# A change to a kernel

A Trainium2 kernel in Tile. Each change is traced through the code before it is run; then its result is given, and at the end why.

## The inputs

From the reference program:

~~~python
D_MODEL = 1024
BATCH = 1
SEQ = 1024
DEPTH = 2
N_A_LAYERS = DEPTH // 2
N_B_LAYERS = DEPTH - N_A_LAYERS
RET_HEADS = 4
RET_QK_DIM = 256
RET_V_DIM = 512
RET_WIDTH = RET_HEADS * RET_V_DIM
RET_QK_WIDTH = RET_HEADS * RET_QK_DIM
RET_CHUNK = 128
ROPE_BASE = 10000.0
SB_HEADS = 8
SB_QK_DIM = 128
SB_V_DIM = 256
SB_QK_WIDTH = SB_HEADS * SB_QK_DIM
SB_WIDTH = SB_HEADS * SB_V_DIM
SB_BLOCK = 128
EPS = 1e-6
kernel_name = "yoco_retention_stickbreaking_hybrid"
_drawn_inputs = setup_inputs
def setup_inputs(seed: int = 0) -> dict:
    key = jax.random.key(seed)
    ks = jax.random.split(key, 12)
    d = D_MODEL
    ret_in_cols = 2 * RET_QK_WIDTH + 2 * RET_WIDTH
    sb_in_cols = SB_QK_WIDTH + SB_WIDTH
    kv_cols = SB_QK_WIDTH + SB_WIDTH
    def gain(k, shape):
        return 1.0 + 0.02 * jax.random.normal(k, shape, jnp.float32)
    def dense(k, shape, fan_in):
        return jax.random.normal(k, shape, jnp.float32) * (fan_in ** -0.5)
    return {
        "x": jax.random.normal(ks[0], (BATCH, SEQ, d), jnp.float32),
        "ret_norm_pre": gain(ks[1], (N_A_LAYERS, d)),
        "ret_w_in": dense(ks[2], (N_A_LAYERS, d, ret_in_cols), d),
        "ret_w_out": dense(ks[3], (N_A_LAYERS, RET_WIDTH, d), RET_WIDTH),
        "ret_norm_post": gain(ks[4], (N_A_LAYERS, d)),
        "kv_norm": gain(ks[5], (d,)),
        "w_kv": dense(ks[6], (d, kv_cols), d),
        "sb_norm_pre": gain(ks[7], (N_B_LAYERS, d)),
        "sb_w_in": dense(ks[8], (N_B_LAYERS, d, sb_in_cols), d),
        "sb_w_out": dense(ks[9], (N_B_LAYERS, SB_WIDTH, d), SB_WIDTH),
        "sb_norm_post": gain(ks[10], (N_B_LAYERS, d)),
    }
def setup_inputs(seed=0):
    import zlib
    import numpy as np
    out = dict(_drawn_inputs(seed))
    spreads = {}
    factors = {'ret_norm_post': 3.309, 'kv_norm': 4.223, 'sb_norm_pre': 4.375, 'sb_norm_post': 5.052}
    for name, (base, spread) in spreads.items():
        noise = np.random.default_rng([zlib.crc32(name.encode()), seed]).standard_normal(out[name].shape)
        drawn = base * np.exp(spread * noise) if base else spread * noise
        out[name] = __import__('jax').numpy.asarray(drawn.astype(out[name].dtype))
    for name, factor in factors.items():
        out[name] = (out[name] * factor).astype(out[name].dtype)
    return out
~~~

## The kernel

This version passes the check below. Parts that the changes do not touch are left out, as marked.

~~~python
import math
from contextlib import ExitStack
import numpy as np
import concourse.bass as bass
import concourse.tile as tile
from concourse import mybir
from concourse._compat import with_exitstack
F32 = mybir.dt.float32
F32R = mybir.dt.float32r
AF = mybir.ActivationFunctionType
ALU = mybir.AluOpType
D = 1024
SEQ = 1024
HT = 512
NH = 4
QK = 256
VD = 512
NPAIR = 4
# ... lines 19 to 21 left out
LEAD = 2
QSCALE = 1.0 / math.sqrt(128.0)
G_PRE, G_POST, G_KV, G_SB, G_SBPOST = range(5)
# ... lines 25 to 37 left out
    def __init__(self, pool, shape, dt, name, tag=None, bufs=None, psum=False, dram=False):
        self.pool, self.shape, self.dt, self.name, self.tag, self.bufs = pool, list(shape), dt, name, tag, bufs
        self.psum, self.dram = psum, dram
        self.real, self.log, self.users, self.left = None, [], 0, 0
        self.at = None
        n = math.prod(self.shape[1:])
        self.grain = 64 if n > 64 else 1
        self.view = View(self, (), np.arange(n, dtype=np.int32).reshape([1] + self.shape[1:]))
    def ap(self):
        if self.real is None:
            kw = dict(tag=self.tag, bufs=self.bufs) if self.bufs else {}
            self.real = self.pool.tile(self.shape, self.dt, name=self.name, **kw)
        return self.real
class View:
    def __init__(self, tile, chain, cells):
        self.tile, self.chain, self.cells = tile, chain, cells
# ... lines 54 to 89 left out
    def ap(self):
        x = self.tile.ap()
        for name, a, kw in self.chain:
            x = x[a[0]] if name == "__getitem__" else getattr(x, name)(*a, **kw)
        return x
# ... lines 95 to 112 left out
    def __init__(self, nc):
        self.nc, self.ops, self.last_weights, self.placed = nc, [], None, set()
        for e, name in enumerate(ENGINES):
            setattr(self, name, Engine(self, e, name))
    def tile(self, pool, shape, dt, name, tag=None, **kw):
        t = Tile(pool, shape, dt, name, tag=tag, **kw)
        if tag is None or tag not in self.placed:
            self.placed.add(tag)
            t.ap()
        return t.view
    def add(self, engine, method, args, kw):
        o = Op()
        o.i, o.engine, o.method, o.args, o.kw = len(self.ops), engine, method, args, kw
# ... lines 126 to 150 left out
        small = sum(1 for x in ins[1:] if x.size() <= 4 < n)
# ... lines 152 to 197 left out
    def __init__(self, rec, e, name):
        self._rec, self._e, self._name = rec, e, name
    def __getattr__(self, method):
        return lambda *a, **kw: self._rec.add(self._e, method, a, kw)
def in_turn_of_buffers(ops):
# ... lines 203 to 206 left out
    live, placed, put, waiting = {}, [None] * len(ops), [], []
# ... lines 208 to 237 left out
class Plan:
# ... lines 239 to 255 left out
        for seq in self.turn.values():
# ... lines 257 to 263 left out
        late = [0.0] * len(self.ops)
# ... lines 265 to 273 left out
    def run(self, late, look=True):
# ... lines 275 to 286 left out
        ahead = {tag: list(seq) for tag, seq in self.turn.items()}
        left = {t: len(u) for t, u in self.users.items()}
        last = dict.fromkeys(self.users, 0.0)
# ... lines 290 to 293 left out
        order = []
# ... lines 295 to 387 left out
    def best(self, rounds=3):
# ... lines 389 to 395 left out
        for _ in range(rounds):
            late = self.limits(when, t + 9000.0)
            order, start, end = self.run(late)
# ... lines 399 to 406 left out
def trunk(ctx, tc, xT, wts, gains, trig, ident_in, cols, grow_in, out):
    nc = rec = Recorder(tc.nc)
    sb = ctx.enter_context(tc.tile_pool(name="sb", bufs=1))
    ps = ctx.enter_context(tc.tile_pool(name="ps", bufs=1, space=bass.MemoryType.PSUM))
    dr = ctx.enter_context(tc.tile_pool(name="dr", bufs=1, space=bass.MemoryType.DRAM))
    BUFS = dict(b=28, f=25, w=7, small=24, col=8, ma=2, mb=2, z=2, o=2)
    GROUP = dict(xh="b", v="b", A="b", AT="b", S="b", ko="b", sgn="b", sc0="b", sc1="b", sc2="f", sc3="f", raw="b", wraw="f", f2="f",
                 sg="f", vo="f", tab="f", acc="f", qk="w", oT="w", whl="w", op="w", on="w")
    cnt = [0]
    def S(tag, shape, dt=F32):
        cnt[0] += 1
        group = GROUP.get(tag, tag)
        return rec.tile(sb, [128] + list(shape), dt, f"{tag}{cnt[0]}", tag=group, bufs=BUFS[group])
    def PS(tag):
        cnt[0] += 1
        return rec.tile(ps, [128, 512], F32, f"p{tag}{cnt[0]}", tag=tag, bufs=BUFS[tag], psum=True)
    def DRAM(name, dt):
        return rec.tile(dr, [128, 1024], dt, name, dram=True)
# ... lines 425 to 428 left out
    def dma(dst, src, eng=nc.sync):
        eng.dma_start(dst.bitcast(F32), src.bitcast(F32))
    V, A_, G, MM = nc.vector, nc.scalar, nc.gpsimd, nc.tensor.matmul
# ... lines 432 to 441 left out
    onesr = rec.tile(sb, [128, 128], F32R, "onesr")
    ones = rec.tile(sb, [128, 128], F32, "ones")
    V.memset(ones[:], 1.0)
    V.tensor_copy(onesr[:], ones[:])
    rouse = PS("z")
    for _ in range(8):
        MM(rouse[:].rearrange("p (a b) -> p a b", a=4), onesr[:], onesr[:].unsqueeze(1).broadcast_to([128, 4, 128]), start=True, stop=True)
    banks4 = ("ma", "ma", "mb", "mb")
    def late_constants():
        dma(ident[:], ident_in)
        dma(cc[:], cols)
        V.tensor_scalar(ncc[:], cc[:, 0:16], -1.0, None, ALU.mult)
# ... lines 454 to 468 stand in the diff
        MM(p, lh, rl, start=False, stop=False, **kw)
        MM(p, ll, rh, start=False, stop=stop, **kw)
    class Chunks(list):
        def __init__(self, chunks, pre=None):
            super().__init__(chunks)
            self.pre = pre
        def __getitem__(self, i):
            x = super().__getitem__(i)
            return Chunks(x, None if i.start else self.pre) if isinstance(i, slice) else x
        def __add__(self, other):
            turn = self[-2]
            def both():
                other.pre()
                turn()
            return Chunks(list(self)[:-2] + [both, self[-1]] + list(other), self.pre)
    def ahead(n, make):
        box = {}
        def get(u):
            if u < n and u not in box:
# ... lines 488 to 603 stand in the diff
            if nxt and nxt.pre and i == len(main) - 2:
                nxt.pre()
            m()
            for k, (steps, lead, tail) in enumerate(sides):
                n = len(main) - lead - tail
                upto = min(len(steps), len(steps) * max(0, i + 1 - lead) // n)
                while done[k] < upto:
                    steps[done[k]]()
                    done[k] += 1
    def sumsq(acc, src, c, eng):
        if not acc:
            acc.append(S("acc", [512]))
            A_.activation(acc[0][:], src, AF.Square)
        else:
            t = S("f2", [512])
            A_.activation(t[:], src, AF.Square)
            eng.tensor_tensor(acc[0][:], acc[0][:], t[:], ALU.add)
    def rstd_col(acc):
        p = PS("z")
        for b in range(4):
            MM(p[:, b:b + 1], acc[:, 128 * b:128 * b + 128], ones[:, 0:1], start=True, stop=True)
        ms = S("small", [4])
        V.tensor_scalar(ms[:], p[:, 0:4], 1.0 / D, EPS, ALU.mult, ALU.add)
        col = S("col", [4])
        G.tensor_tensor(col[:], ms[:], mhalf[:, 0:4], ALU.pow)
        return col
    def diag(col):
        d = hl("sgn")
        for b in range(4):
            n = slice(128 * b, 128 * b + 128)
            V.tensor_scalar(d[:, 0, n], ident[:], col[:, b:b + 1], None, ALU.mult)
            V.scalar_tensor_tensor(d[:, 1, n], ident[:], col[:, b:b + 1], f32(d[:, 0, n]), ALU.mult, ALU.subtract)
        return d
# ... lines 637 to 649 left out
    def keep_row(d):
        p = PS("z")
        for l in range(2):
            MM(p[:], onesr[:], d[:, l, :], start=l == 0, stop=l == 1)
        row = S("acc", [512])
        A_.activation(row[:], p[:], AF.Copy)
        return row
    def split(dst, src, scale=None):
        if scale is None:
            A_.activation(dst[0], src, AF.Copy)
            V.tensor_tensor(dst[1], src, f32(dst[0]), ALU.subtract)
        else:
            A_.activation(dst[0], src, AF.Copy, scale=scale)
            V.scalar_tensor_tensor(dst[1], src, scale, f32(dst[0]), ALU.mult, ALU.subtract)
# ... lines 664 to 670 stand in the diff
    aqk_d = [[[rec.tile(dr, [128, 512], F32, f"aqk{t}{h}{n}", dram=True) for n in range(4)] for h in range(NH)] for t in range(2)]
# ... lines 672 to 677 stand in the diff
    def a_prep():
        X = Ctx()
        X.op = {n: [None] * 4 for n in range(1, 8)}
        X.u = {7: [None] * 4, 2: [None] * 4}
        X.raw = [[None] * 4, [None] * 4]
        X.acc, X.col, X.d, X.row = [None, None], [None, None], [None, None], [None, None]
        X.cos, X.sin, X.big = [None, None], [None, None], {}
        def tables():
            for t in range(2):
                X.cos[t], X.sin[t] = S("tab", [512]), S("tab", [512])
                dma(X.cos[t][:], trig[0, :, HT * t:HT * t + HT])
                dma(X.sin[t][:], trig[1, :, HT * t:HT * t + HT])
        def hi_lo(x, src, scale=None):
# ... lines 691 to 695 left out
        def load(t, i, parts=(1, 0)):
            if X.raw[t][i] is None:
                X.raw[t][i] = S("S", [2, 512])
            raw = X.raw[t][i]
            for c in parts:
                k = 128 * (i + 4 * c)
                for o, w in ((0, 128), (128, 384)) if t and i == 0 and c else ((0, 512),):
                    dma(raw[:, c, o:o + w], xT[k:k + 128, HT * t + o:HT * t + o + w])
# ... lines 704 to 729 left out
        def col(t):
# ... lines 731 to 733 left out
        def row(t):
            X.row[t] = keep_row(X.d[t])
# ... lines 736 to 768 left out
        X.load, X.unnormed, X.squares, X.tables = load, unnormed, squares, tables
        X.stat = [[lambda f=f, t=t: f(t) for f in (col, dia, row)] for t in range(2)]
        X.late = [lambda f=f, i=i: f(i) for f in (op56, op34, op27) for i in range(4)]
        X.op1 = [lambda i=i: op1(i) for i in range(4)]
        return X
    def rope(x1, x2, cos, sin):
        t1, t2, t3, t4 = [S("f2", [512]) for _ in range(4)]
# ... lines 776 to 782 left out
    class AHead:
        def __init__(self, t, h):
            self.t, self.h = t, h
# ... lines 786 to 803 left out
        def scores(self):
# ... lines 805 to 816 left out
            def score(jb):
# ... lines 818 to 824 left out
                G.affine_select(s[:, :, 0:128], f32(s[:, :, 0:128]), [[0, 2], [1, 128]], ALU.is_ge, 0.0,
                                base=0, channel_multiplier=-1)
# ... lines 827 to 830 left out
        def mix(self):
# ... lines 832 to 857 left out
            def o(ib):
# ... lines 859 to 863 left out
                blocks = range(ib + 1) if self.t or ib < 3 else (3,)
# ... lines 865 to 883 left out
            late = []
# ... lines 885 to 891 left out
            def first():
# ... lines 893 to 901 left out
        def gate(self):
            box = {}
            def step(ib):
# ... lines 905 to 907 left out
                V.tensor_tensor(on, on, self.sg[ib][:], ALU.mult)
                pt = PS("z")
                il = slice(128 * ib, 128 * ib + 128)
                for e in range(4):
                    nc.tensor.transpose(pt[:, 128 * e:128 * e + 128], on[:, 128 * e:128 * e + 128], ident[:])
                A_.activation(o[:, :, il], pt[:].rearrange("p (e n) -> p e n", e=4), AF.Copy)
                if ib == 3:
# ... lines 915 to 923 stand in the diff
        def pieces(self, x):
            return x[:, 0, :], x[:, 1, :]
        def weights(self, n, i):
            def load(j, half):
                raw = S("raw", [1024])
                dma(raw[:], wts[self.base + 8 * j + 4 * half + i])
                return raw
            def plus(a, b):
                V.tensor_tensor(a[:], a[:], b[:], ALU.add)
                return a
            w = S("whl", [2, 1024], F32R)
            if n in (1, 2, 4):
                a = load(*{1: (0, 0), 2: (0, 1), 4: (1, 1)}[n])
            elif n == 7:
                a = plus(load(1, 0), load(0, 0))
            elif n == 6:
                a = self.s[i]
            elif n == 5:
                a = self.s[i] = plus(load(1, 0), load(1, 1))
            else:
                a = plus(self.s[i], load(0, 0))
                a = plus(load(0, 1), a)
            split(self.pieces(w), a[:])
            return w
# ... lines 948 to 954 stand in the diff
                a = load(*{1: (1, 0), 2: (1, 1), 3: (0, 1)}[n])
            elif n in (5, 7):
                a, b = (load(1, 0), load(0, 0)) if n == 5 else (load(0, 1), load(0, 0))
                V.tensor_tensor(a[:], a[:], b[:], ALU.subtract)
                if n == 5:
                    self.x[i] = a
            else:
                a, b = self.x[i], load(0, 1) if n == 6 else load(1, 1)
# ... lines 963 to 970 stand in the diff
                k[n, b] = S("f2", [512])
                A_.activation(k[n, b][:], p[:], AF.Copy)
            elif n == 6:
                u, y = S("f2", [512]), self.y(0, 0, b)
                V.tensor_tensor(u[:], p[:], k[1, b][:], ALU.add)
                V.tensor_tensor(y, u[:], k[3, b][:], ALU.add)
                k[6, b] = u
                self.put(0, 0, b, y)
            elif n == 7:
                u, y = k[6, b], self.y(0, 1, b)
                V.tensor_tensor(u[:], p[:], u[:], ALU.add)
                V.scalar_tensor_tensor(y, u[:], -1.0, k[5, b][:], ALU.mult, ALU.subtract)
                self.put(0, 1, b, y)
            elif n == 4:
                y = self.y(1, 1, b)
                V.scalar_tensor_tensor(y, p[:], -1.0, k[6, b][:], ALU.mult, ALU.subtract)
                self.put(1, 1, b, y)
            else:
# ... lines 989 to 998 stand in the diff
                self.get(at)
                self.get(at + 1)
                if i == 0 and n != 3:
                    self.banks[n] = [PS(tag) for tag in banks4]
            w, x = self.get(at)
            banks = self.banks[5 if n == 3 else n]
# ... lines 1005 to 1011 stand in the diff
        def chunks(self, *which):
            first = self.units.index((which[0], 0))
            return Chunks([lambda n=n, i=i, kk=kk: self.chunk(n, i, kk) for n in which for i in range(4) for kk in range(2)],
                          lambda: self.get(first))
    def a_post(t, acc, hold):
        box = {}
        def stat1():
            box["col"] = rstd_col(acc[0])
        def stat2():
            box["d"] = short_row(box["col"]) if t else diag(box["col"])
        def row():
            box["rows"] = psum_row(box["d"]) if t else keep_row(box["d"])
            box["acc"] = S("acc", [512])
        def load(k):
            y, raw = box[k] = hold[k % 4][:, k // 4], S("tab", [512])
            dma(raw[:], xT[128 * k:128 * k + 128, HT * t:HT * t + HT])
        def add(k):
            c2, c = divmod(k, 2)
            y, raw = box[k]
            V.scalar_tensor_tensor(y[:], y[:], gcol(G_POST, k), box["rows"][:], ALU.mult, ALU.mult)
            V.tensor_tensor(y[:], y[:], raw[:], ALU.add)
            dma(h_d[t][c2][:, 512 * c:512 * c + 512], y[:])
# ... lines 1034 to 1039 left out
                V.tensor_tensor(box["acc"][:], box["acc"][:], raw[:], ALU.add)
# ... lines 1041 to 1043 left out
    def in_turn(n, lead, load, add, square=None):
# ... lines 1045 to 1056 left out
    def pair(k):
        if k % 3 == 2:
            return S("tab", [512]), S("tab", [512])
        x = S("S", [2, 512])
        return x[:, 0], x[:, 1]
    def c_stats(t):
        box = {}
        def dia():
            box["d"] = short_row(colh[t]) if t else diag(colh[t])
        def row():
            rowh[t] = psum_row(box["d"]) if t else keep_row(box["d"])
        return [dia, row]
    def h_rows(t, i, hold):
        raw = hold[t][i]
        V.tensor_tensor(raw[:], raw[:], rowh[t][:].unsqueeze(1).broadcast_to([128, 2, 512]), ALU.mult)
        return raw
    def c_prep(hold):
        X = Ctx()
        X.op = {n: [None] * 4 for n in range(1, 8)}
        X.raw = [None] * 4
        X.big = {}
# ... lines 1078 to 1086 left out
        def early(i, c):
# ... lines 1088 to 1090 left out
        def rows(i):
            a, b = X.raw[i], h_rows(1, i, hold)
            t6 = S("f2", [512])
            V.tensor_tensor(a[:, 0], a[:, 0], b[:, 0], ALU.subtract)
            V.scalar_tensor_tensor(t6[:], a[:, 0], -1.0, b[:, 1], ALU.mult, ALU.subtract)
            V.scalar_tensor_tensor(a[:, 1], t6[:], -1.0, a[:, 1], ALU.mult, ALU.subtract)
            hi_lo(6, i, t6[:])
            X.raw[i] = a, b
# ... lines 1099 to 1108 left out
        return X, [lambda i=i: early(i, 1) for i in range(4)], [lambda i=i: early(i, 0) for i in range(4)], \
            [lambda f=f, i=i: f(i) for f in (rows, fives, sevens, rest) for i in range(4)]
    class Group:
        def __init__(self, base, kind, gain, X, banks, order, early=(), keep=True, alone=False):
# ... lines 1113 to 1127 left out
        def left(self, n, i):
# ... lines 1129 to 1134 left out
            def load(j, half, kt):
                raw = S("wraw", [512])
                dma(raw[:], wts[self.base + 4 * j + 2 * half + kt // 2, :, 512 * (kt % 2):512 * (kt % 2) + 512])
                return raw[:]
# ... lines 1139 to 1180 left out
        def put(self, t, j, b, src, sign):
            kind = self.kind
            if self.turned:
                t = 1 - t
            scale = None if sign > 0 else -1.0
# ... lines 1186 to 1192 left out
            elif kind in "KQ":
                h = 4 * j + b
                if kind == "Q":
                    scale = QSCALE * sign
# ... lines 1197 to 1211 left out
        def chunks(self, *which):
            kept, early = self.kept, self.early
# ... lines 1214 to 1220 left out
            def scaled(n, b, x, res=None):
                c = kept[n, b]
                res = res or c
                if self.raw:
                    col = self.X.col[0 if n == 7 else 1][:, b:b + 1]
# ... lines 1226 to 1233 left out
            def done(n, b, p):
# ... lines 1235 to 1267 left out
            def chunk(n, i, kk):
                at = self.units.index((n, i))
# ... lines 1270 to 1280 left out
                banks = self.banks[self.onto.get(n, n)]
                fresh = n in self.starts
                x = (self.X.u if self.raw and n in early else self.X.op)[n][kt]
                if self.base == 0 and n == 2 and kt < 2:
                    cl = slice(512 * kk, 512 * kk + 512)
# ... lines 1286 to 1289 left out
                for b in range(4):
                    p = banks[b]
                    if self.kind[0] in "Vvg":
                        bl, cl = slice(128 * b, 128 * b + 128), slice(512 * kk, 512 * kk + 512)
                        mm3(p[:], x[:, 0, bl], x[:, 1, bl], w[:, 0, cl], w[:, 1, cl], fresh and kt == 0, kt == 3, goes_on=not fresh)
                    else:
                        cl = slice(512 * kk + 128 * b, 512 * kk + 128 * b + 128)
                        mm3(p[:], w[:, 0, cl], w[:, 1, cl], x[:, 0, :], x[:, 1, :], fresh and kt == 0, kt == 3, goes_on=not fresh)
                if kt == 3:
                    for b in range(4):
                        done(n, b, banks[b])
            first, last = self.units.index((which[0], 0)), self.units.index((which[-1], 1))
            return Chunks([lambda n=n, i=i, kk=kk: chunk(n, i, kk) for n in which for i in range(2) for kk in range(2)],
# ... lines 1303 to 1316 stand in the diff
                dma(flat(x), kq_d[self.t][self.pr][n][:])
            if self.t:
                self.ko = hl("ko")
                dma(flat(self.ko), kq_d[0][self.pr][hh][:])
            if hh == 0:
                self.v = []
                for b in range(4):
                    x = S("v", [2, 2, 256], F32R)
                    dma(x[:].rearrange("p h l e -> p (h l e)"), v_d[self.t][self.pr][b][:])
                    self.v.append(x)
        def rows(self, hh):
            box = {}
            def row(tb, part):
# ... lines 1330 to 1332 left out
                K, Q, off = self.kq[hh], self.kq[2 + hh], self.off
# ... lines 1334 to 1353 left out
        def mix(self, hh):
            blocks = ([(0, s) for s in range(4)] if self.t else []) + [(1, s) for s in range(4)]
            nb = len(blocks)
            at, vv = [None] * nb, [None] * nb
            box = {}
            def turn(i):
# ... lines 1360 to 1372 left out
                tl = slice(128 * t0, 512)
                split((at[i][:, 0, tl], at[i][:, 1, tl]), p[:, tl])
            def mul(i):
                own, s = blocks[i]
                tl = slice(128 * s if own else 0, 512)
                if i == 0:
                    box["po"] = [PS("o"), PS("o")]
                    box["g"] = []
                    for e in range(2):
                        g = S("sg", [512])
                        dma(g[:], g_d[self.t][self.pr][2 * hh + e][:])
                        box["g"].append(g)
                vh, vl = vv[i]
                for e in range(2):
                    el = slice(128 * e, 128 * e + 128)
                    mm3(box["po"][e][:, tl], vh[:, el], vl[:, el], at[i][:, 0, tl], at[i][:, 1, tl], i == 0, i == nb - 1)
            def step(i):
                if i < nb:
                    turn(i)
# ... lines 1392 to 1430 stand in the diff
            if tb == 0:
# ... lines 1432 to 1481 stand in the diff
        def go(main, sides=None):
            if pend:
                m, s = pend.pop()
                merge(m, *(s() if s else []), nxt=main)
# ... lines 1486 to 1499 stand in the diff
            def sides():
                x = [(U[k].mix() + U[k].give + U[k].gate(), 0, 0)]
                if k < 7:
                    x.append((U[k + 1].scores(), 0, 0))
                return x
            return sides
        main = groups[0].chunks(2)
        X.load(1, 0, (1,))
        X.unnormed(1, 0)
        main.pre()
# ... lines 1510 to 1522 left out
        go(groups[4].chunks(7), lambda: [(X.late[:4], 0, 0)])
        for at, group in enumerate(groups):
            if at == 0:
                go(group.chunks(*order[0]), lambda: [(X.late[4:], 0, 4)])
            elif at == 5:
                go(group.chunks(1, 2))
                go(group.chunks(6), lambda: [(U[0].scores(), 0, 0)])
                for k, n in enumerate((7, 4, 5, 3)):
                    go(group.chunks(n), unit(k))
            else:
                if at == 2:
# ... lines 1534 to 1540 stand in the diff
        X, load, plain, late = c_prep(hold)
        post0, post1 = a_post(0, acc[0], hold[0]), []
        go(Y.chunks(4), lambda: [(post0[:9], 0, 0)])
# ... lines 1544 to 1592 stand in the diff
        rec.emit(order)
def _shape_constants():
    half = QK // 2
    inv = (np.float32(1.0) / (np.float32(10000.0) ** (np.arange(half, dtype=np.float32) / np.float32(half)))).astype(np.float32)
    ang = (np.arange(SEQ, dtype=np.float32)[None, :] * inv[:, None]).astype(np.float32)
    trig = np.stack([np.cos(ang.astype(np.float64)), np.sin(ang.astype(np.float64))]).astype(np.float32)
    cols = np.zeros((128, 32), np.float64)
    p = np.arange(128, dtype=np.float64)
    for h in range(NH):
        for b in range(4):
            lg = math.log1p(-(2.0 ** (-5.0 - h)))
            t = 128 * b + p
            cols[:, 4 * h + b] = np.exp(-lg * t)
            cols[:, 16 + 4 * h + b] = EPS * 256.0 * np.exp(-2.0 * lg * t)
# ... lines 1607 to 1616 stand in the diff
    from concourse.bass_utils import run_bass_kernel_spmd
    x = np.asarray(x)
    wi, wo = np.asarray(ret_w_in)[0], np.asarray(ret_w_out)[0]
    wk, si, so = np.asarray(w_kv), np.asarray(sb_w_in)[0], np.asarray(sb_w_out)[0]
# ... lines 1621 to 1635 stand in the diff
    ins = {
        "xT": np.ascontiguousarray(x[0].T),
        "wts": np.ascontiguousarray(np.concatenate(units)),
        "gains": np.ascontiguousarray(gains.transpose(2, 0, 1).reshape(128, 40)),
        "trig": trig,
        "ident": ident,
        "cols": cols,
        "grow": np.ascontiguousarray(np.broadcast_to(np.asarray(sb_norm_post).reshape(1, D), (128, D))),
    }
    nc = bacc.Bacc("TRN2", target_bir_lowering=False, num_devices=1, dynamic_dma_scratch_size=1024)
    arrays, args = {}, []
# ... lines 1647 to 1655 stand in the diff
~~~

## The check

Each version is built for the chip and then run in the instruction-level simulator with its race detector on. The run must end, and the outputs must be finite and agree with the reference within bounds. A version can fail by a data race, a semaphore race, a deadlock, NaN or inf, wrong values, a read of memory that it has not written, or a refusal by the build. The simulator fills memory that was never written with NaN and refuses most reads of bytes that still belong to an earlier tile. Tile gives a tile its slot at its first write; tiles of one tag take their slots in the order in which the code first writes them, while other ready work may be reordered; a deadlock over slots is found when the kernel is built.

## Change 1, to the kernel above

~~~diff
--- before.py
+++ after.py
@@ -454,15 +454,6 @@
         V.tensor_copy(identr[:], ident[:])
     def gcol(which, c):
         return gn[:, which * 8 + c:which * 8 + c + 1]
-    def unit(idx, gain=None):
-        w = S("whl", [2, 1024], F32R)
-        for c in range(2):
-            o = 512 * c
-            raw = S("wraw", [512])
-            dma(raw[:], wts[idx, :, o:o + 512])
-            for a, b, g in [(p[0] - o, p[1] - o, p[2]) for p in gain if o <= p[0] < o + 512] if gain else [(0, 512, None)]:
-                split((w[:, 0, o + a:o + b], w[:, 1, o + a:o + b]), raw[:, a:b], g)
-        return w
     def mm3(p, lh, ll, rh, rl, start, stop, goes_on=False):
         kw = dict(skip_group_check=True) if goes_on else {}
         MM(p, lh, rh, start=start, stop=False, **kw)
@@ -488,116 +479,6 @@
                 box[u] = make(u)
             return box.get(u)
         return get
-    def proj(base, xh, typ, evac, gain=None):
-        box = {}
-        get = ahead(4, lambda kk: unit(base + kk, gain(kk) if gain else None))
-        def chunk(j):
-            kk, half, c = j // 4, j // 2 % 2, j % 2
-            i = 2 * kk + c
-            if j == 0:
-                box["b"] = [PS(n) for n in banks4]
-            w, x, banks = get(kk), xh[i], box["b"]
-            if j % 4 == LEAD:
-                get(kk + 1)
-            for b in (2 * half, 2 * half + 1):
-                bl = slice(128 * b, 128 * b + 128)
-                if typ == "N":
-                    n = slice(512 * c + 128 * b, 512 * c + 128 * b + 128)
-                    mm3(banks[b][:], w[:, 0, n], w[:, 1, n], x[:, 0, :], x[:, 1, :], i == 0, i == 7)
-                else:
-                    n = slice(512 * c, 512 * c + 512)
-                    mm3(banks[b][:], x[:, 0, bl], x[:, 1, bl], w[:, 0, n], w[:, 1, n], i == 0, i == 7)
-            if j >= 12 and c:
-                evac(2 * half, banks)
-        return Chunks([lambda j=j: chunk(j) for j in range(16)], lambda: get(0))
-    def outproj(base, oT, y_d, first, acc=None, tags=None, hold=None):
-        box = {}
-        get = ahead(4, lambda ng: unit(base + ng))
-        def sum_so_far(c):
-            if hold is None:
-                y = S("f2", [512])
-            else:
-                if c < 4:
-                    hold.append(S("S", [2, 512]))
-                y = hold[c % 4][:, c // 4]
-            if not first:
-                dma(y[:], y_d[c])
-            return y
-        sums = ahead(8, sum_so_far)
-        def chunk(j):
-            c, half = divmod(j, 2)
-            ng, b = divmod(c, 2)
-            w = get(ng)
-            if j % 4 == LEAD:
-                get(ng + 1)
-            if half == 0:
-                box["p"] = PS(tags[c % 4] if tags and c < 4 else banks4[c % 4])
-                sums(c)
-                if not first:
-                    sums(c + 1)
-                    sums(c + 2)
-            p, y = box["p"], sums(c)
-            for e in (2 * half, 2 * half + 1):
-                n = slice(256 * e + 128 * b, 256 * e + 128 * b + 128)
-                mm3(p[:], w[:, 0, n], w[:, 1, n], oT()[e][:, 0, :], oT()[e][:, 1, :], e == 0, e == 3)
-            if half == 0:
-                return
-            if first:
-                A_.activation(y[:], p[:], AF.Copy)
-            else:
-                V.tensor_tensor(y[:], p[:], y[:], ALU.add)
-            if hold is None:
-                dma(y_d[c], y[:])
-            if acc is not None:
-                sumsq(acc, y[:], c, G if hold is None else V)
-        def pre():
-            get(0)
-            if not first:
-                sums(0)
-                sums(1)
-        return Chunks([lambda j=j: chunk(j) for j in range(16)], pre)
-    def outproj_rows(base, oT, y_d, first, done=None):
-        box = {}
-        get = ahead(4, lambda u: unit(base + u))
-        def sum_so_far(c):
-            y = S("f2", [512])
-            if not first:
-                dma(y[:], y_d[c])
-            return y
-        sums = ahead(8, sum_so_far)
-        def chunk(j):
-            c, half = divmod(j, 2)
-            nh, tb = divmod(c, 4)
-            w = get(2 * nh + half)
-            if tb == 2:
-                get(2 * nh + half + 1)
-            if half == 0:
-                box["p"] = PS(banks4[c % 4])
-                sums(c)
-                if not first:
-                    sums(c + 1)
-                    sums(c + 2)
-            p, y, tl = box["p"], sums(c), slice(128 * tb, 128 * tb + 128)
-            for e in range(2):
-                x, n = oT()[2 * half + e], slice(512 * e, 512 * e + 512)
-                k = 2 * half + e
-                mm3(p[:], x[:, 0, tl], x[:, 1, tl], w[:, 0, n], w[:, 1, n], k == 0, k == 3)
-            if half == 0:
-                return
-            if first:
-                A_.activation(y[:], p[:], AF.Copy)
-            else:
-                V.tensor_tensor(y[:], p[:], y[:], ALU.add)
-            if done:
-                done(nh, tb, y)
-            else:
-                dma(y_d[c], y[:])
-        def pre():
-            get(0)
-            if not first:
-                sums(0)
-                sums(1)
-        return Chunks([lambda j=j: chunk(j) for j in range(16)], pre)
     def merge(main, *sides, nxt=None):
         done = [0] * len(sides)
         for i, m in enumerate(main):
@@ -664,7 +545,6 @@
     def flat(x):
         return x[:, :, :].rearrange("p a b -> p (a b)")
     st_d = [[DRAM(f"st{h}{d}", F32R) for d in range(2)] for h in range(NH)]
-    y_d = [[rec.tile(dr, [128, 512], F32, f"y{t}{c}", dram=True) for c in range(8)] for t in range(2)]
     h_d = [[DRAM(f"h{t}{c}", F32) for c in range(4)] for t in range(2)]
     o_d = [[[DRAM(f"o{t}{h}{n}", F32) for n in range(2)] for h in range(NH)] for t in range(2)]
     av_d = [[[rec.tile(dr, [128, 512], F32, f"av{t}{h}{b}", dram=True) for b in range(4)] for h in range(NH)] for t in range(2)]
@@ -672,6 +552,7 @@
     ag_d = [[[rec.tile(dr, [128, 512], F32, f"ag{t}{h}{b}", dram=True) for b in range(4)] for h in range(NH)] for t in range(2)]
     kq_d = [[[DRAM(f"kq{t}{p}{n}", F32R) for n in range(4)] for p in range(NPAIR)] for t in range(2)]
     v_d = [[[DRAM(f"v{t}{p}{b}", F32R) for b in range(4)] for p in range(NPAIR)] for t in range(2)]
+    oc_d = [[[DRAM(f"oc{t}{p}{n}", F32) for n in range(2)] for p in range(NPAIR)] for t in range(2)]
     g_d = [[[rec.tile(dr, [128, 512], F32, f"g{t}{p}{f}", dram=True) for f in range(4)] for p in range(NPAIR)] for t in range(2)]
     class Ctx:
         pass
@@ -915,9 +796,9 @@
                     for n in range(2):
                         dma(o_d[self.t][self.h][n][:], o[:, 2 * n:2 * n + 2].rearrange("p a b -> p (a b)"))
             return [lambda ib=ib: step(ib) for ib in range(4)]
-    class AOut:
-        def __init__(self, base, hold, acc):
-            self.base, self.hold, self.acc = base, hold, acc
+    class Out:
+        def __init__(self, base, o_d, turned, y, put):
+            self.base, self.o_d, self.turned, self.y, self.put = base, o_d, turned, y, put
             self.units = [(n, i) for n in (1, 5, 3, 6, 7, 4, 2) for i in range(4)]
             self.get = ahead(28, lambda at: (self.weights(*self.units[at]), self.operand(*self.units[at])))
             self.banks, self.kept, self.s, self.x = {}, {}, {}, {}
@@ -948,7 +829,7 @@
         def operand(self, n, i):
             def load(t, half):
                 raw = S("raw", [1024])
-                dma(raw[:], o_d[t][2 * half + i // 2][i % 2][:])
+                dma(raw[:], self.o_d[t][2 * half + i // 2][i % 2][:])
                 return raw
             x = S("op", [2, 1024], F32R)
             if n in (1, 2, 3):
@@ -963,8 +844,6 @@
                 V.scalar_tensor_tensor(a[:], a[:], -1.0, b[:], ALU.mult, ALU.subtract)
             split(self.pieces(x), a[:])
             return x
-        def put(self, t, j, b, y):
-            sumsq(self.acc[t], y, 4 * j + b, V)
         def done(self, n, b, p):
             k = self.kept
             if n in (1, 5, 3):
@@ -989,10 +868,6 @@
                 y = self.y(1, 0, b)
                 V.tensor_tensor(y, p[:], k[1, b][:], ALU.add)
                 self.put(1, 0, b, y)
-        def y(self, t, j, b):
-            if self.hold[t][b] is None:
-                self.hold[t][b] = S("S", [2, 512])
-            return self.hold[t][b][:, j]
         def chunk(self, n, i, kk):
             at = self.units.index((n, i))
             if kk == 0:
@@ -1005,7 +880,8 @@
             sl = slice(512 * kk, 512 * kk + 512)
             for b in range(4):
                 cl = slice(512 * kk + 128 * b, 512 * kk + 128 * b + 128)
-                mm3(banks[b][:], w[:, 0, cl], w[:, 1, cl], x[:, 0, sl], x[:, 1, sl], n != 3 and i + kk == 0, i == 3 and kk == 1, goes_on=n == 3)
+                l, r = (x, w) if self.turned else (w, x)
+                mm3(banks[b][:], l[:, 0, cl], l[:, 1, cl], r[:, 0, sl], r[:, 1, sl], n != 3 and i + kk == 0, i == 3 and kk == 1, goes_on=n == 3)
             if i == 3 and kk == 1:
                 for b in range(4):
                     self.done(n, b, banks[b])
@@ -1303,14 +1179,9 @@
                           lambda: self.get(first))
     class CPair:
         def __init__(self, t, pr):
-            self.t, self.pr, self.base, self.off = t, pr, 112 + 16 * t + 4 * pr, HT * t
-            self.oT = [None] * 4
+            self.t, self.pr, self.off = t, pr, HT * t
             self.A = [[], []]
             self.kq = [None] * 4
-        def out(self, y_d, acc=None, done=None):
-            if self.t:
-                return outproj_rows(self.base, lambda: self.oT, y_d, self.pr == 0, done)
-            return outproj(self.base, lambda: self.oT, y_d, self.pr == 0, acc)
         def load(self, hh):
             for n in (hh, 2 + hh):
                 x = self.kq[n] = hl("ko")
@@ -1392,39 +1263,14 @@
                 if i >= SKEW:
                     mul(i - SKEW)
             def gate():
+                o = S("S", [2, 512])
                 for e in range(2):
-                    j = 2 * hh + e
-                    g = box["g"][e]
-                    V.tensor_tensor(g[:], box["po"][e][:], g[:], ALU.mult)
-                    if e == 0:
-                        self.o = S("oT", [2, 2, 512], F32R)
-                    x = self.oT[j] = self.o[:, e]
-                    split((x[:, 0, :], x[:, 1, :]), g[:])
+                    V.tensor_tensor(o[:, e], box["po"][e][:], box["g"][e][:], ALU.mult)
+                dma(oc_d[self.t][self.pr][hh][:], o[:].rearrange("p a b -> p (a b)"))
             return [lambda i=i: step(i) for i in range(nb + SKEW)] + [gate]
-    def c_post(t, y_d, acc):
-        box = {}
-        def stat1():
-            box["col"] = rstd_col(acc[0])
-        def stat2():
-            box["d"] = diag(box["col"])
-        def row():
-            box["rows"] = keep_row(box["d"])
-        def load(k):
-            c2, c = divmod(k, 2)
-            y, raw = box[k] = pair(k)
-            dma(y[:], y_d[k])
-            dma(raw[:], h_d[t][c2][:, 512 * c:512 * c + 512])
-        def add(k):
-            y, raw = box[k]
-            V.scalar_tensor_tensor(y[:], y[:], gcol(G_SBPOST, k), box["rows"][:], ALU.mult, ALU.mult)
-            V.tensor_tensor(y[:], y[:], raw[:], ALU.add)
-            dma(out[128 * k:128 * k + 128, HT * t:HT * t + HT], y[:])
-        return [stat1, stat2, row] + in_turn(8, 2, load, add)
-    def finish():
+    def finish(t):
         ht, box, parts = [], {}, [None] * 4
         def fetch():
-            box["g"] = S("A", [1024])
-            dma(box["g"][:], grow_in)
             for _ in range(4):
                 ht.append(S("A", [1024]))
         def turn(nh, tb):
@@ -1432,50 +1278,39 @@
                 box["h"] = []
                 for c2 in (2 * nh, 2 * nh + 1):
                     h = S("A", [1024])
-                    dma(h[:], h_d[1][c2][:])
+                    dma(h[:], h_d[t][c2][:])
                     box["h"].append(h)
             p = PS("z")
             for k in range(4):
                 o = 512 * (k % 2) + 128 * tb
                 nc.tensor.transpose(p[:, 128 * k:128 * k + 128], box["h"][k // 2][:, o:o + 128], ident[:])
             A_.activation(ht[tb][:, 512 * nh:512 * nh + 512], p[:], AF.Copy)
-        def write(y, r, h, rows):
-            V.scalar_tensor_tensor(y[:], y[:], r[:], h, ALU.mult, ALU.add)
-            dma(rows, y[:])
-        scaled = {}
         def done(nh, tb, y):
-            ms, q = S("small", [1]), S("f2", [512])
-            A_.activation(q[:], y[:], AF.Square, scale=1.0 / math.sqrt(D), accum_out=ms[:])
-            if nh:
-                m0, y0 = parts[tb]
-                r = S("col", [4])
-                A_.activation(ms[:], ms[:], AF.Sqrt, bias=m0[:])
-                V.reciprocal(r[:, 0:1], ms[:])
-            else:
+            if not gain:
+                gain.append(S("A", [1024]))
+                dma(gain[0][:], grow_in)
+            ms, q, cl = S("small", [1]), S("f2", [512]), slice(512 * nh, 512 * nh + 512)
+            A_.activation(q[:], y, AF.Square, scale=1.0 / math.sqrt(D), accum_out=ms[:])
+            if parts[tb] is None:
                 if tb == 0:
                     A_.activation(warm[:, 0:1], ms[:], AF.Sqrt)
                 V.tensor_scalar(ms[:], ms[:], EPS, None, ALU.add)
-            both = None
-            if tb < 2:
-                if nh == 0:
-                    scaled[tb] = S("A", [1024])
-                both = scaled[tb]
-                z = both[:, 512 * nh:512 * nh + 512]
-            else:
-                z = S("f2", [512])
-            V.tensor_tensor(z[:], y[:], box["g"][:, 512 * nh:512 * nh + 512], ALU.mult)
-            if nh == 0:
+                z = S("A", [1024])
+                V.tensor_tensor(z[:, cl], y, gain[0][:, cl], ALU.mult)
                 parts[tb] = ms, z
                 return
-            y = z
-            rows = out.rearrange("(t h) c -> t h c", h=2)[128 * tb:128 * tb + 128, :, HT:]
-            if both is None:
-                write(y0, r[:, 0:1], ht[tb][:, 0:512], rows[:, 0])
-                write(y, r[:, 0:1], ht[tb][:, 512:1024], rows[:, 1])
-            else:
-                V.scalar_tensor_tensor(both[:], both[:], r[:, 0:1], ht[tb][:], ALU.mult, ALU.add)
-                dma(rows, both[:].rearrange("p (h c) -> p h c", h=2))
+            m0, z = parts[tb]
+            r = S("col", [4])
+            A_.activation(ms[:], ms[:], AF.Sqrt, bias=m0[:])
+            V.reciprocal(r[:, 0:1], ms[:])
+            V.tensor_tensor(z[:, cl], y, gain[0][:, cl], ALU.mult)
+            rows = out[HT * t + 128 * tb:HT * t + 128 * tb + 128, :]
+            for c in (1 - nh, nh) if t and tb >= 2 else (None,):
+                n = slice(512 * c, 512 * c + 512) if c is not None else slice(0, 1024)
+                V.scalar_tensor_tensor(z[:, n], z[:, n], r[:, 0:1], ht[tb][:, n], ALU.mult, ALU.add)
+                dma(rows[:, n], z[:, n])
         return [fetch] + [lambda nh=nh, tb=tb: turn(nh, tb) for nh in range(2) for tb in range(4)], done
+    gain = []
     colh, rowh = [None, None], [None, None]
     def run():
         pend = []
@@ -1486,14 +1321,14 @@
             if main is not None:
                 pend.append((main, sides))
         sets = (banks4, ("z", "z", "o", "o"))
-        def make_groups(base, kinds, X, early, keep, last=(2, 1, 6, 5, 3, 7, 4)):
-            order = [tuple(n for n in ((1, 2, 6, 5, 7, 3, 4) if at < 5 else last) if n not in early[at]) for at in range(6)]
-            return order, [Group(base + 8 * at, kind, gain, X, sets[::-1] if at % 2 and at < 5 else sets, order[at], early[at], keep[at], at == 5 and last[0] == 1)
+        def make_groups(base, kinds, X, early, keep, alone):
+            order = [tuple(n for n in ((1, 2, 6, 7, 4, 5, 3) if at in alone else (1, 2, 6, 5, 7, 3, 4)) if n not in early[at]) for at in range(6)]
+            return order, [Group(base + 8 * at, kind, gain, X, sets[::-1] if at % 2 and at not in alone else sets, order[at], early[at], keep[at], at in alone)
                            for at, (kind, gain) in enumerate(kinds)]
         X = a_prep()
         kinds = (("v0", None), ("g0", None), ("k", None), ("q", None), ("v1", None), ("g1", None))
         early = ((2, 7), (2, 7), (), (), (2, 7), ())
-        order, groups = make_groups(0, kinds, X, early, (True, False, True, True, False, True), (1, 2, 6, 7, 4, 5, 3))
+        order, groups = make_groups(0, kinds, X, early, (True, False, True, True, False, True), (5,))
         order[4] = (1, 6, 4, 5, 3)
         U = [AHead(t, h) for t, h in ((0, 0), (1, 0), (0, 1), (1, 1), (0, 2), (0, 3), (1, 2), (1, 3))]
         def unit(k):
@@ -1534,7 +1369,11 @@
                     X.tables()
                 go(group.chunks(*order[at]))
         hold, acc = [[None] * 4 for _ in range(2)], [[], []]
-        Y = AOut(48, hold, acc)
+        def held(t, j, b):
+            if hold[t][b] is None:
+                hold[t][b] = S("S", [2, 512])
+            return hold[t][b][:, j]
+        Y = Out(48, o_d, False, held, lambda t, j, b, y: sumsq(acc[t], y, 4 * j + b, V))
         for k, n in enumerate((1, 5, 3, 6)):
             go(Y.chunks(n), unit(4 + k))
         go(Y.chunks(7))
@@ -1544,49 +1383,38 @@
         go(Y.chunks(2), lambda: [(post0[9:] + c_stats(0) + load, 0, 0)])
         kinds = (("K", G_KV), ("Q", G_SB), ("V0", G_KV), ("G0", G_SB), ("V1", G_KV), ("G1", G_SB))
         early = ((2,), (2,), (2,), (2,), (2,), (2,))
-        order, groups = make_groups(64, kinds, X, early, (False,) * 6)
+        order, groups = make_groups(64, kinds, X, early, (False,) * 6, (4, 5))
         post = a_post(1, acc[1], hold[1])
         steps = [[(post[:3], 2, 0)], [(plain + post[3:6], 0, 0)], [(post[6:9], 0, 0)], [(post[9:], 0, 0)], [(c_stats(1), 0, 0)], [(late[:2], 0, 0)]]
         for at in range(6):
             go(groups[at].chunks(2), lambda at=at: steps[at])
-        P = [[CPair(t, p) for p in range(NPAIR)] for t in range(2)]
-        for at, group in enumerate(groups):
-            if at < 5:
-                go(group.chunks(*order[at]), (lambda: [(late[2:], 0, 16)]) if at == 0 else None)
-            else:
-                go(group.chunks(*order[at][:-2]))
-                go(group.chunks(7), lambda: [(P[0][0].rows(0) + P[0][0].mix(0), 0, 0)])
-                go(group.chunks(4), lambda: [(P[0][0].rows(1) + P[0][0].mix(1), 0, 0), (P[0][1].rows(0), 0, 0)])
+        heads = [(0, 0), (0, 1), (1, 0), (1, 1), (0, 2), (0, 3), (1, 2), (1, 3)]
+        P = {h: CPair(*h) for h in heads}
+        seq = [(h, hh) for h in heads for hh in range(2)]
+        def head(k):
+            h, hh = seq[k]
+            x = [(P[h].mix(hh), 0, 0)]
+            if k + 1 < len(seq):
+                h, hh = seq[k + 1]
+                x.append((P[h].rows(hh), 0, 0))
+            return x
+        for at, group in enumerate(groups[:4]):
+            go(group.chunks(*order[at]), (lambda: [(late[2:], 0, 16)]) if at == 0 else None)
+        for at, first in ((4, 0), (5, 4)):
+            n = order[at]
+            go(groups[at].chunks(n[0]), None if first else lambda: [(P[seq[0][0]].rows(0), 0, 0)])
+            for k in range(4):
+                go(groups[at].chunks(n[k + 1]), lambda k=k: head(first + k))
+            go(groups[at].chunks(n[5]))
+        turns, done = zip(*[finish(t) for t in range(2)])
+        Y = Out(112, oc_d, True, lambda t, j, b: S("f2", [512])[:], lambda t, j, b, y: done[t](j, b, y))
+        for k, n in enumerate((1, 5, 3, 6)):
+            for half in range(2):
+                go(Y.chunks(n)[4 * half:4 * half + 4], lambda k=k, half=half: head(8 + 2 * k + half))
+        go(Y.chunks(7), lambda: [(turns[0], 0, 0)])
+        go(Y.chunks(4), lambda: [(turns[1], 0, 0)])
+        go(Y.chunks(2))
         go(None)
-        heads = [(0, 0), (0, 1), (1, 0), (0, 2), (1, 1), (0, 3), (1, 2), (1, 3)]
-        fill = [None, (0, 0), (0, 1), (1, 0), (0, 2), (1, 1), (0, 3), (1, 2)]
-        seq = [(t, p, hh) for t, p in heads for hh in range(2)]
-        acc, post = [], []
-        turns, done = finish()
-        for k, (t, p, hh) in enumerate(seq):
-            if k < 2:
-                continue
-            steps = P[t][p].mix(hh)
-            rows = []
-            if k + 1 < len(seq):
-                t1, p1, hh1 = seq[k + 1]
-                rows = P[t1][p1].rows(hh1)
-            f = fill[k // 2]
-            if f is None:
-                merge(steps, (rows, 0, 0))
-                continue
-            if hh == 0:
-                out_c = P[f[0]][f[1]].out(y_d[f[0]], acc if f == (0, 3) else None)
-                out_c.pre()
-            side = []
-            if k >= 14:
-                side = post[:6] if k == 14 else post[6:]
-            merge(out_c[:8] if hh == 0 else out_c[8:], (steps, 0, 0), (rows, 0, 0), (side, 0, 0), (turns if k == 15 else [], 0, 0))
-            if f == (0, 3) and hh == 1:
-                post = c_post(0, y_d[0], acc)
-        last = P[1][3].out(y_d[1], done=done)
-        last.pre()
-        merge(last)
     run()
     end, order, start = Plan(in_turn_of_buffers(rec.ops)).best()
     with tc.manual_schedule():
@@ -1607,10 +1435,6 @@
     return trig, np.eye(128, dtype=np.float32), cols.astype(np.float32)
 def _in_units(w):
     return w.reshape(4, 2, 128, 512).transpose(0, 2, 1, 3).reshape(4, 128, 1024)
-def _out_units(w):
-    return w.reshape(4, 128, 4, 256).transpose(2, 1, 0, 3).reshape(4, 128, 1024)
-def _row_units(w):
-    return w.reshape(2, 2, 128, 2, 512).transpose(3, 0, 2, 1, 4).reshape(4, 128, 1024)
 def kernel(x, ret_norm_pre, ret_w_in, ret_w_out, ret_norm_post, kv_norm, w_kv,
            sb_norm_pre, sb_w_in, sb_w_out, sb_norm_post):
     import concourse.bacc as bacc
@@ -1621,15 +1445,11 @@
     units = []
     for a in (2048, 4096, 1024, 0, 3072, 5120):
         units += [_in_units(wi[:, a:a + 512]), _in_units(wi[:, a + 512:a + 1024])]
-    for j in range(2):
-        for half in range(2):
-            units.append(_in_units(wo[1024 * half:1024 * half + 1024, 512 * j:512 * j + 512]))
+    blocks = [(slice(1024 * half, 1024 * half + 1024), slice(512 * j, 512 * j + 512)) for j in range(2) for half in range(2)]
+    units += [_in_units(wo[b]) for b in blocks]
     for w, a in ((wk, 0), (si, 0), (wk, 1024), (si, 1024), (wk, 2048), (si, 2048)):
         units += [_in_units(w[:, a:a + 512]), _in_units(w[:, a + 512:a + 1024])]
-    for p in range(NPAIR):
-        units.append(_out_units(so[512 * p:512 * p + 512]))
-    for p in range(NPAIR):
-        units.append(_row_units(so[512 * p:512 * p + 512]))
+    units += [_in_units(so[b]) for b in blocks]
     gains = np.stack([np.asarray(g).reshape(8, 128) for g in
                       (ret_norm_pre, ret_norm_post, kv_norm, sb_norm_pre, sb_norm_post)])
     trig, ident, cols = _shape_constants()
@@ -1647,9 +1467,8 @@
     for name, a in ins.items():
         arrays[f"in_{name}_dram"] = a
         args.append(nc.dram_tensor(f"in_{name}_dram", a.shape, mybir.dt.from_np(a.dtype), kind="ExternalInput").ap())
-    args.append(nc.dram_tensor("out_0_dram", (D, SEQ), F32, kind="ExternalOutput").ap())
+    args.append(nc.dram_tensor("out_0_dram", (SEQ, D), F32, kind="ExternalOutput").ap())
     with tile.TileContext(nc) as tc:
         trunk(tc, *args)
     r = run_bass_kernel_spmd(nc, [arrays], core_ids=[0])
-    o = r.results[0]["out_0_dram"]
-    return np.concatenate([o[:, :HT].T, o[:, HT:].reshape(HT, D)])[None]
+    return r.results[0]["out_0_dram"][None]
~~~

### Trace

1. The diff in its order.
 - `unit`, `proj`, `outproj`, `outproj_rows` removed, with their `wraw`, `f2` and bank uses.
 - `y_d` removed. `oc_d` added, DRAM [128, 1024] per t, pair, n.
 - `AOut` becomes `Out(base, o_d, turned, y, put)`. `operand` reads `self.o_d`; `y` and `put` are passed in; `chunk` swaps the matmul operands when `turned`.
 - `CPair` loses `base`, `oT` and `out`. Its `gate` writes an `S` tile and stores it in `oc_d`.
 - `c_post` removed. `finish(t)` takes both halves, with tag `A` tiles for `ht`, `gain` and `z`, and `f2` for squares.
 - `make_groups` takes `alone`. C groups 4 and 5 run alone, on the set starting with `banks4`.
 - The schedule in `run`: heads beside groups 4 and 5 and beside `Y`; `turns[0]` beside product 7, `turns[1]` beside product 4.
 - Host: the units for `so` are packed as for `wo`, and the output is (SEQ, D).

2. Unit indices. Group A uses 12 blocks of 4 units, 0..47. `wo` has 4 blocks, 48..63. C has 12 blocks, 64..111. `so` has 4 blocks, 112..127. `Out(112, ...)` reads `self.base + 8 * j + 4 * half + i`, at most 112+8+4+3 = 127, the last unit. Closed.

3. Feature order of `oc_d`. `gate` stores `o[:, e]` for head hh of pair p, so `oc_d[t][p][hh]` holds features 512p + 256hh + 128e. `operand` loads `self.o_d[t][2 * half + i // 2][i % 2]`, which is features 1024half + 256i + 128e. `_in_units` reshapes to (4, 2, 128, 512), so weight unit i holds rows 256i + 128e with e as the column half. Both use `kk` as e. They agree.

4. Operands turned. `l, r = (x, w)`: the stationary operand is `x[:, 0, cl]`, 128 tokens of block b; the moving operand is `w[:, 0, sl]`, 512 features. The output is [128 tokens, 512 features], one bank. The operation is `lhsT.T @ rhs`, so each product is the transpose of the unturned one, and sums of products carry over blockwise. `done(nh, tb, y)` takes j as feature half and b as token block. Closed.

5. `gate` in `CPair`: VectorE takes one PSUM input `box["po"][e]` and one SBUF input `box["g"][e]`, and writes SBUF. The Trainium skill's PSUM page allows at most one tensor input from PSUM for a VectorE instruction; that is kept. The DMA reads SBUF, not PSUM.

6. Is each `oc_d` read recorded after its write? `seq` 0..7 are heads of (0,0), (0,1), (1,0), (1,1), run beside groups 4 and 5. Their V and gate features come from groups 2 and 3, which are finished.
 - Product 1 loads (t=1, half=0), pairs 0 and 1 of t=1, `seq` 4..7. Its `pre` runs inside the merge of `groups[5].chunks(n[5])`, after `head(7)`. Holds.
 - Product 5 uses half 0 of both t. Holds.
 - Product 3 loads (0, 1), `seq` 8..11, beside products 1 and 5. The get of (3, 0) happens during product 5 and reads `oc_d[0][2][0]`, written by `seq` 8. (3, 3) reads `oc_d[0][3][1]`, from `seq` 11, and is fetched at chunk (3, 2, 0), after that merge ended. Holds.
 - Product 6 uses (0, 1). Product 7 uses (0, 1) and (0, 0). Products 4 and 2 use (1, 1), `seq` 12..15, which end with product 6. Holds.
 - `head(7)` records the rows of `seq` 8, pair 2. Its `v_d` comes from group 4, complete by then. The gates of pair 2 are read in `mix`, at `head(8)`, after group 5. Holds.

7. Order of results into `finish`. `Out.done` puts (0,0) at product 6, (0,1) at 7, (1,1) at 4 and (1,0) at 2. For t=0 the first visit is nh=0 and the second nh=1. For t=1 it is nh=1, then nh=0. `if parts[tb] is None` with `cl` handles either order: the `z` half `cl` is written each time, so `z` is complete at the second visit. `gain[0]` is loaded before its first use. Closed.

8. The second visit also reads `ht[tb]`. Who writes it, and when? `fetch` only creates the four tiles. `turn(nh, tb)` writes `ht[tb][:, 512 * nh:512 * nh + 512]`. The steps in order are fetch, (0,0), (0,1), (0,2), (0,3), (1,0), (1,1), (1,2), (1,3): 9 steps.
 `go(Y.chunks(7), lambda: [(turns[0], 0, 0)])` merges these with product 7 itself, since `go` appends `(main, sides)` together and later calls `merge(m, *(s() ...), nxt=main)`.
 `Y.chunks(7)` has 4 × 2 = 8 chunks. `merge` calls `m()` first, then runs the sides up to `len(steps) * max(0, i + 1 - lead) // n`, with n = 8.
 - i=0: 9//8 = 1 step, fetch.
 - i=3: 36//8 = 4 steps, through (0,2).
 - i=6: 63//8 = 7 steps, through (1,1).
 - i=7: `m()` runs first, then 72//8 = 9 steps.

9. What does `m()` at i=7 record? It is chunk (7, 3, 1), where `if i == 3 and kk == 1:` calls `self.done(n, b, banks[b])` for b = 0..3. Each calls `self.put(0, 1, b, y)`, hence `done[0](1, b, y)` at once. `parts[tb]` is set from product 6, so the second-visit branch runs. With t = 0 the loop is `(None,)` and n is 0:1024:
 `V.scalar_tensor_tensor(z[:, n], z[:, n], r[:, 0:1], ht[tb][:, n], ALU.mult, ALU.add)`.
 - tb=0: turns (0,0) and (1,0) are recorded. Complete.
 - tb=1: (0,1) and (1,1). Complete.
 - tb=2: (0,2) only. Columns 512..1023 of `ht[2]` have no writer yet; (1,2) is recorded after this read.
 - tb=3: the same, with (1,3).

10. Could reordering rescue it? In recorded order the read precedes the write, so the relation between them is write-after-read, which keeps the copy from PSUM behind the read. No edge can put the later transpose's result before it. The recorder's dependency lines are left out; nothing printed turns a later write into a source for an earlier read. `ht` shares group `b`, 28 slots cycled through many tiles of A and C, so those bytes hold an earlier tile's data or were never written.

11. The t=1 side. `turns[1]` runs beside product 4, whose results are the first visit for t=1 and do not read `ht`. The second visit comes at product 2, after all nine steps. No fault there. The removed code ran all turns at k == 15, before `merge(last)` recorded any `done`, so the early read is new.

12. Remaining places. Group's handling of `alone` together with an early product 2 is left out, as are `starts`, `onto` and the space logic of `in_turn_of_buffers`. Neither its banks nor a slot total for groups `b` and `f` can be formed. The output row slice `out[HT * t + 128 * tb: ...]` stays inside (1024, 1024). The host returns `[None]` of (SEQ, D), the reference layout.

13. Weighing. The read of the unwritten half of `ht[2]` and `ht[3]` follows from printed lines and does not depend on timing. A slot deadlock at the build or a fault in the unseen alone mode is possible but unsupported. The forecast is a refused read of bytes that the tile has not written.

Verdict before the run: it reads memory that it has not written, or goes out of bounds (chance of passing: 5 in 100).

### Result

The version read memory that it had not written, or went out of bounds.

~~~text
RuntimeError: Attempt to read data for sbuf tensor A2773_15116 (id: 2242) accessed memory that's potentially conflicting with
  - raw2780_14913 (line 49, id: 2203)
~~~

## Trying a fix

Step 9 found this fault. With `fetch` taking A2771 to A2774, A2773 is `ht[2]`, whose columns 512 to 1023 have no earlier writer; raw2780, the second weight load for unit (7, 2), held those bytes before.

~~~diff
--- before.py
+++ after.py
@@ -1412,5 +1412,5 @@
             for half in range(2):
                 go(Y.chunks(n)[4 * half:4 * half + 4], lambda k=k, half=half: head(8 + 2 * k + half))
-        go(Y.chunks(7), lambda: [(turns[0], 0, 0)])
+        go(Y.chunks(7), lambda: [(turns[0], 0, 1)])
         go(Y.chunks(4), lambda: [(turns[1], 0, 0)])
         go(Y.chunks(2))
~~~

A tail of 1 makes n = 7, so after i=6 the count is 9 * 7 // 7 = 9: all eight turns are recorded before the chunk at i=7 calls `done[0](1, b, y)`. No tile is added; turns only move earlier, so slots of group `b` are held slightly longer. `turns[1]` already ends before product 2. Values beyond this read are unchecked so far, and a slot order or a hidden fault could still fail, but passing is likely. Chance of passing: 87 in 100.

The patched version passed the check.

The run confirms that recording every turn before the last chunk of product 7 removes the refused read, and that slots and values then pass the check; the patched version was not run on a chip. The patch cures the fault by order alone. `turns[1]` needs no such mend, since its second visits come in product 2.

## Why change 1 failed

The rule is one of recorded order: a write recorded after a read cannot feed that read. The check adds its stated refusal of bytes that still belong to an earlier tile. Before the change, all turns were recorded ahead of `merge(last)`, so no `done` could meet a half-written `ht[tb]`. A chip would be harmed (not run): the residual added to output rows 256 to 511, columns 512 to 1023, would not be the right values.

The trace in hindsight. Steps 8 and 9 decided it, and both hold. Step 10 left open whether the bytes were an earlier tile's or never written; the message settles it for the tile that it names. Step 10 also rested on left-out dependency lines, and the refused read agrees with it. Step 12 set aside the `alone` mode and the slot totals; the patched version keeps that mode and the same pools and passes, which settles both for that version in the simulator. Step 11 holds too: `turns[1]` keeps tail 0 in the patched version.

To carry over. When side steps are spread over a product's chunks and one of those chunks reads what the steps write, compute which steps are recorded before that chunk, not by the end of the merge.
